# A change to a kernel

A Trainium2 kernel in raw Bass. Each change is traced through the code before it is run; then its result is given, and at the end why.

## The inputs

From the reference program:

~~~python
D_MODEL = 1024
BATCH = 1
SEQ = 512
DEPTH = 1
CHUNK = 64
N_LEFT_CHUNKS = 8
BAND = (N_LEFT_CHUNKS + 1) * CHUNK
ATT_HEADS = 8
ATT_HEAD_DIM = 64
D_ATT = ATT_HEADS * ATT_HEAD_DIM
D_CONV = D_MODEL // 2
CONV_WIDTH = 3
MAX_REL = 128
N_REL = 2 * MAX_REL + 1
EPS = 1e-6
NEG_BIG = -1e30
IN_SIZES = (D_ATT, D_ATT, D_ATT, D_ATT, D_CONV, D_CONV, D_CONV, D_CONV, D_MODEL, D_MODEL)
IN_COLS = sum(IN_SIZES)
IN_SPLITS = tuple(int(s) for s in np.cumsum(IN_SIZES)[:-1])
DEPTH_2 = 2
HEAD_DIM = 128
N_HEADS_A = 4
A_WIDTH = N_HEADS_A * HEAD_DIM
IDX_HEADS = 8
IDX_DIM = 64
IDX_TOPK_MAX = 256
N_HEADS_B = 4
GLA_DK = 64
GLA_DV = 128
GLA_GATE_RANK = 16
GLA_TAU = 16.0
B_WIDTH = N_HEADS_B * GLA_DV
N_HEADS_C = 8
C_WIDTH = N_HEADS_C * HEAD_DIM
SB_QBLOCK = 128
ROPE_THETA = 500000.0
ROPE_FRACTION = 4
D_FF = 4 * D_MODEL
N_EVEN = (DEPTH_2 + 1) // 2
N_ODD = DEPTH_2 // 2
AB_PROJ = sum(AB_SIZES)
_drawn_inputs = setup_inputs
def setup_inputs(seed=0):
    out = dict(first_inputs(seed))
    for name, value in second_inputs(seed + 1).items():
        if name != "x":
            out[name + "_2"] = value
    return out
def setup_inputs(seed=0):
    import zlib
    import numpy as np
    out = dict(_drawn_inputs(seed))
    spreads = {}
    factors = {'rel_bias': 4.642,
     'conv_b': 4.54,
     'gq_a_2': 8.0,
     'gk_a_2': 8.0,
     'b_gate_2': 2.978,
     'g_gla_2': 6.639,
     'gq_c_2': 8.0,
     'gk_c_2': 8.0}
    for name, (base, spread) in spreads.items():
        noise = np.random.default_rng([zlib.crc32(name.encode()), seed]).standard_normal(out[name].shape)
        drawn = base * np.exp(spread * noise) if base else spread * noise
        out[name] = __import__('jax').numpy.asarray(drawn.astype(out[name].dtype))
    for name, factor in factors.items():
        out[name] = (out[name] * factor).astype(out[name].dtype)
    return out
~~~

## The kernel

This version passes the check below. Parts that the changes do not touch are left out, as marked.

~~~python
from contextlib import ExitStack
import numpy as np
import concourse.bass as bass
from concourse import mybir
P = 128
S = 512
D = 1024
KC = D // P
NT = S // P
TW = 256
CH = 64
NCH = S // CH
# ... lines 13 to 17 left out
F = mybir.dt.float32
R = mybir.dt.float32r
# ... lines 20 to 45 left out
X, Y, V = ("C0", "C1"), ("C2", "AV"), ("ST", "SX")
ADDS, PRODUCTS = 12, 7
B11, B21, B12, B22 = range(4)
class Part:
    def __init__(self, f, p):
        self.f, self.p, self.g = f, p, 4 * f + p
        self.st = Step(FFN[f], p)
        self.first, self.last = p == 0, p == 3
# ... lines 54 to 59 left out
    def half(self, i, a):
        return self.halves + 2 * i + a + 1
    def added(self, i):
        n = (2, 2, 4, 6, 8, 10, 12)[i]
        return self.adds + n + (2 if self.last and i else 0)
class Step:
# ... lines 66 to 74 left out
    def slot(self, k):
        return (self.t0 + k) % 2
# ... lines 77 to 79 left out
    def bank(self, k):
# ... lines 81 to 83 left out
class Tally:
    def __init__(self, eng, sem):
        self.eng, self.sem, self.done, self.k, self.i, self.per = eng, sem, 0, 0, None, 0
    def loop(self, i, per):
        self.i, self.per, self.k = i, per, 0
    def end(self, n):
        assert self.k == self.per, (self.k, self.per)
        self.done, self.i, self.k = self.done + n * self.per, None, 0
# ... lines 92 to 99 left out
def build(nc, xT, wst, quart_d, par_d, wg_d, rb_d, small_d, mask_d, tab_d, tok_d, gain_d, twice_d, out):
    with ExitStack() as ctx:
# ... lines 102 to 105 left out
        raw = [sb(f"raw{s}", [P, KC, TW]) for s in range(2)]
        wh = [sb(f"wh{s}", [P, KC, TW], R) for s in range(2)]
        wl = [sb(f"wl{s}", [P, KC, TW], R) for s in range(2)]
# ... lines 109 to 113 left out
        mh, ml, oh, ol = ch, cl, nh, nl
        wide = sb("wide", [P, 16, S])
# ... lines 116 to 130 left out
        ps = {b: ctx.enter_context(nc.psum_tensor(f"ps_{b}", [P, S], F))
# ... lines 132 to 140 left out
        ROOT = (tmp[:, 5, :], tmp[:, 6, :], tmp[:, 7, :])
# ... lines 142 to 148 left out
        TOK = [tuple(tokn[:, 8 + 20 * n + 4 * j:12 + 20 * n + 4 * j] for j in range(5)) for n in range(2)]
# ... lines 150 to 165 left out
        w_hi, w_lo = sem("w_hi"), sem("w_lo")
        done = {b: sem(f"done_{b}") for b in ps}
# ... lines 168 to 176 left out
        half_hi, half_lo, half_done = sem("half_hi"), sem("half_lo"), sem("half_done")
# ... lines 178 to 180 left out
        second_hi, next_hi, acc_clear, acc_added = sem("second_hi"), sem("next_hi"), sem("acc_clear"), sem("acc_added")
# ... lines 182 to 186 left out
        third_hi, third_lo = sem("third_hi"), sem("third_lo")
        sq_whole, sq_low = sem("sq_whole"), sem("sq_low")
# ... lines 189 to 200 left out
        stored = sem("stored")
        def passed(eng, sem_, n):
            eng.wait_ge(sem_, n + 1)
        use, count = {}, {}
        def book(bank, key):
            use[key] = (bank, count.get(bank, 0))
            count[bank] = count.get(bank, 0) + 1
# ... lines 208 to 220 left out
        IDX = [(t, hh) for t in (1, 2, 3) for hh in range(8)]
# ... lines 222 to 227 left out
        for b, key in Z:
# ... lines 229 to 240 left out
        for p in range(2):
# ... lines 242 to 258 left out
            book("C2", ("gout", p, 1))
        book("C0", ("stat",))
        def book_group(prev, g):
            if prev in (10, 18):
# ... lines 263 to 270 stand in the diff
                book_turns(hd)
                book("AV", ("av", hd))
            for hd in (8 + 2 * g, 9 + 2 * g) if g is not None else ():
                book("ST", ("qT", hd))
                book("SX", ("kT", hd))
        for prev, g in ((None, 0), (8, 1), (10, None)):
            book_group(prev, g)
# ... lines 278 to 283 stand in the diff
        def stands(eng, st, k):
            passed(eng, moved[f"G{st.bank(k)}"], st.block_use(k) + 1)
        def ready(eng, key):
            b, n = use[key]
            passed(eng, done[b], n + 1)
        def release(ins, key):
            ins.then_inc(moved[use[key][0]], 1)
        def bank_of(key):
            return ps[use[key][0]]
        def state_bank(p, c):
            return ("state", p, c // 4 + 2 * (c % 2)), c // 2 % 2 * 256
        STAT, SQ = {}, {}
        nst = nsq = 0
        for key in ([("norm", 0), ("norm", 2), ("norm", 1)] + [("gla", p, j) for p in range(2) for j in range(2)]
                    + [("norm", 3), ("norm", 4)]
                    + [("qk", n) for n in range(8, 24)] + [("norm", 5)]):
# ... lines 300 to 311 left out
        HALVES = (((0, 0, 384), (1, 384, 384)), ((2, 768, 512),))
# ... lines 313 to 325 left out
        ring_hi, ring_lo = (flat(x).rearrange("p (s c n) -> p s c n", s=4, c=4) for x in (oh, ol))
        RING = (0, 1, 2, 3, 0, 2, 1)
        W_SUMMED = {3: 0, 4: 2, 2: 4, 5: 6}
# ... lines 329 to 334 stand in the diff
        @block.sync
        def _(sp):
            def load(slot, tile):
                sp.dma_start(raw[slot][:].rearrange("p k n -> p (k n)"),
                             wst[tile].rearrange("a p n -> (a p) n") if not isinstance(tile, int)
                             else wst[tile]).then_inc(raw_full[slot], 16)
# ... lines 341 to 345 left out
            for c in range(KC):
                s, j = 2 * c // KC, c % (KC // 2)
                sem_ = raw_full[s] if c in LAST else weight_in[c]
                sp.dma_start(wide_chunk(raw, c), wst[s][:, j * S:(j + 1) * S]).then_inc(sem_, 16)
                if c == 0:
                    sp.dma_start(h[:, 0, 0:TW], xT[0:P, 0:TW]).then_inc(x_half, 16)
                    sp.dma_start(h[:, 0, TW:S], xT[0:P, TW:S]).then_inc(h_in[0], 16)
                    continue
                sp.dma_start(h[:, c, :], xT[c * P:(c + 1) * P, :]).then_inc(h_in[c], 16)
            sp.wait_ge(w_lo, 1)
            load_half(0)
            load_half(1)
            sp.wait_ge(w_lo, 2)
# ... lines 359 to 398 left out
            def layer_loads(f):
# ... lines 400 to 408 left out
                for p in range(4):
# ... lines 410 to 414 left out
                    sp.wait_ge(half_lo, pt.half(2, 1))
                    load(t % 2, t)
                    if not pt.last:
                        sp.wait_ge(half_lo, pt.half(4, 1))
                        load_quarter(Part(f, p + 1), B12, b12)
                    sp.wait_ge(half_lo, pt.half(5, 1))
                    load((t + 1) % 2, t + 1)
                    if not pt.last:
                        sp.wait_ge(half_lo, pt.half(6, 1))
# ... lines 424 to 434 left out
            end = Part(1, 3)
            def store(b, n):
                sp.dma_start(out[b * P:(b + 1) * P, n * S:(n + 1) * S], accumulator(b, n)).then_inc(stored, 16)
            for i, t, n in ((0, 0, 0), (4, 1, 1), (5, 1, 0)):
# ... lines 439 to 448 stand in the diff
            booked = {}
            def take(key):
                b, n = use[key]
                assert booked.get(b, 0) == n, (key, booked.get(b, 0), n)
                booked[b] = n + 1
                passed(pe, moved[b], n)
# ... lines 455 to 457 left out
            def give_block(ins, st, k):
                ins.then_inc(done[f"G{st.bank(k)}"], 1)
            def need_tile(st, k):
                pe.wait_ge(w_lo, st.tile(k) + 1)
            def three(o, ah, al, bh, bl, first, last):
                mm(o, ah, bh, start=first, stop=False)
                mm(o, ah, bl, start=False, stop=False)
                return mm(o, al, bh, start=False, stop=last)
            def project(st, k, tile, col, xh, xl, chunks=range(KC), xoff=0, each=None, end=False):
                o = take_block(st, k)
                s = st.slot(tile)
                chunks = list(chunks)
# ... lines 470 to 475 left out
            def project_some(st, k, xh, xl, chunks, first, last):
                o = take_block(st, k) if first else ps[f"G{st.bank(k)}"]
                s, col = st.slot(k // 2), k % 2 * P
                for c in chunks:
                    ins = three(o[:], wh[s][:, c, col:col + P], wl[s][:, c, col:col + P], xh[:, c, :], xl[:, c, :],
                                first and c == chunks[0], last and c == chunks[-1])
                if last:
                    give_block(ins, st, k)
# ... lines 484 to 597 left out
            for c in range(KC):
# ... lines 599 to 604 left out
                for k, (b, key) in enumerate(Z):
                    col = slice(k * P, (k + 1) * P)
# ... lines 607 to 621 left out
            with pe.Fori(0, 4) as i:
                st = Step("mix1", i)
                qs, ks = tmp[:, 0, :], tmp[:, 1, :]
                def block_(k):
                    if k % 2 == 0:
                        need_tile(st, k // 2)
                    project(st, k, k // 2, k % 2 * P, nh, nl)
# ... lines 629 to 654 left out
                def av():
# ... lines 656 to 743 left out
            for p in range(2):
# ... lines 745 to 765 left out
                for k in range(6):
# ... lines 767 to 789 left out
                            last = nc.tensor.transpose(ps["C0"][:, t * P:(t + 1) * P], kd[:, t * P:(t + 1) * P], ident)
# ... lines 791 to 794 left out
                    if k == 4:
# ... lines 796 to 800 left out
                        for c in range(NCH - 1):
                            key, col = state_bank(p, c)
# ... lines 803 to 808 left out
                            if c in (2, 3, 5, 6):
                                last.then_inc(done[use[key][0]], 1)
# ... lines 811 to 822 left out
                for c in range(1, NCH):
                    for a in range(2):
                        key, rows = ("gout", p, a), slice(64 * a, 64 * a + 64)
                        last = mm(bank_of(key)[:, c * CH:(c + 1) * CH],
                                  states[rows, (c - 1) * 256 + a * P:(c - 1) * 256 + (a + 1) * P],
                                  qe[rows, c * CH:(c + 1) * CH], start=False, stop=c == NCH - 1,
# ... lines 829 to 838 stand in the diff
                before = Step(name, g - 1)
                qkbuf = [wide[:, 8 + n, :] for n in range(4)]
                vbuf = values_of(g - 1)
                def block_(k, tile, col, each=None):
                    if k % 2 == 0:
                        need_tile(st, tile)
                    if k < 4 and name == "stick":
                        project(st, k, tile, col, mh, ml, each=each)
                    else:
                        project_v(st, k, tile, k % 2, each=each, after=k - 2 if name == "stick" and g == 0 else None)
                def stat_at(n, key):
                    return lambda c: head_stat(key) if c == n else None
# ... lines 851 to 855 left out
                def upright(g, k):
# ... lines 857 to 864 left out
                    for a, key in enumerate(keys):
# ... lines 866 to 868 left out
                        if pair:
                            ins.then_inc(done[use[key][0]], 1)
                    if not pair:
                        ins.then_inc(q_turn, 1)
                def do_av(x, hh):
                    take(("av", hh))
                    stands(pe, before, 4)
                    stands(pe, before, 5)
                    for j in range(NT):
                        settled(pe, ("turn", hh, TBANK[j]))
                        if name == "stick":
                            if hh == 19:
                                pe.wait_ge(last_diag_set, j // 2 + 1)
                            else:
                                pe.wait_ge(diag_set, 2 * (hh - 12) + (j // 2 + 1))
                        last = mm(bank_of(("av", hh))[:, j * P:S], vbuf[:, j, x * P:(x + 1) * P],
                                  MIX_PT[side(hh)][:, TOFF[j]:TOFF[j] + (NT - j) * P], start=j == 0, stop=j == NT - 1)
                    last.then_inc(done[use[("av", hh)][0]], 1)
# ... lines 887 to 893 left out
                def do_turns(x):
                    turns(prev + x, need(prev + x))
# ... lines 896 to 900 left out
                if hd is None:
                    so_, standing, mixed = ahead
# ... lines 903 to 906 left out
                    if name == "stick":
                        pe.wait_ge(st_applied, STAT[("qk", 23)] + 1)
                        do_scores(1)
                    for c in standing[3:]:
                        mixed(c)
# ... lines 912 to 933 stand in the diff
                    if g:
                        upright(0, 2)
                        upright(0, 3)
                    block_(1, 0, P)
# ... lines 938 to 956 left out
                if first_blocks is not None:
                    first_blocks()
                    head_stat(("qk", qk0))
                    block_(4, 2, 0, stat_at(8, ("qk", qk0 + 1)))
                    block_(5, 2, P, stat_at(12, ("qk", qk0 + 2)))
                    return
                if name == "stick" and g == 1:
# ... lines 964 to 970 stand in the diff
                else:
                    block_(0, 0, 0)
                    block_(1, 0, P)
                    head_stat(("qk", qk0))
# ... lines 975 to 993 left out
            def OUT_CHUNK(hd):
                return hd - (8 if hd < 12 else 12)
# ... lines 996 to 1000 left out
            def mixed1(c):
                settled(pe, ("av", 12 + c))
            def rest_of_output(name):
                for k in range(2, 8):
# ... lines 1005 to 1013 stand in the diff
            for g in range(2):
                attention_group("dsa", g, 8 + 2 * g, 6 + 2 * g if g else None, 0, softmaxed)
            attention_group("dsa", 2, None, 10, 0, softmaxed,
                            ahead=(Step("outab", 0), [4, 5, 6, 7, 0, 1], mixed0))
            rest_of_output("outab")
            def up_block(pt, k, each=None):
                st, s, col = pt.st, pt.up_slot(k // 2), k % 2 * P
# ... lines 1021 to 1023 left out
                for c in range(KC):
                    if each is not None:
                        each(c)
                    ins = three(o[:], wh[s][:, c, col:col + P], wl[s][:, c, col:col + P], mh[:, c, :], ml[:, c, :],
                                c == 0, c == KC - 1)
                give_block(ins, st, k)
# ... lines 1030 to 1050 stand in the diff
                    if c % 2 == 0:
                        pe.wait_ge(half_lo, pt.half(i, c // 2))
                    need(c)
                    for b in range(2):
                        ins = chunk_(c, b)
                    if c % 2:
                        ins.then_inc(half_done, 1)
# ... lines 1058 to 1072 left out
            def first_turns():
                pt = Part(0, 3)
                pe.wait_ge(acc_added, pt.added(5))
                for f in range(4):
                    turn_back(f, BACK[f])
            def layer(f):
                for p in range(4):
                    pt = Part(f, p)
                    for k in range(8):
                        up_block(pt, k, fed_by((3, 5)[f]) if pt.first and k == 0 else None)
# ... lines 1083 to 1088 stand in the diff
                        pe.wait_ge(first_pair_lo, 4 * pt.g + c + 1)
                    def second_pair(c):
                        pe.wait_ge(second_pair_lo, 4 * pt.g + c + 1)
# ... lines 1092 to 1095 left out
                    if not pt.first:
                        pe.wait_ge(acc_added, pt.adds)
# ... lines 1098 to 1101 left out
                    pe.wait_ge(acc_added, pt.added(0))
                    product(pt, 2, X, False, second_pair)
                    product(pt, 3, Y, True, second_pair)
                    pe.wait_ge(acc_added, pt.added(2))
                    pe.wait_ge(s1_lo, pt.g + 1)
                    product(pt, 4, X, False, lambda c: None)
                    pe.wait_ge(acc_added, pt.added(3))
                    product(pt, 5, Y, False, last_pair)
                    pe.wait_ge(acc_added, pt.added(4))
                    product(pt, 6, X, False, last_pair, first_turns if pt.last and not f else lambda: None,
                            pt.last and f == 1)
            def first_stick_blocks():
                st, end = Step("stick", 0), Part(0, 3)
                def some(blocks, chunks):
                    for c in chunks:
                        pe.wait_ge(n_lo, 8 * LO_OF[4] + c + 1)
                        for k in blocks:
                            o, s, col = ps[EARLY.get(k, f"G{st.bank(k)}")], st.slot(k // 2), k % 2 * P
                            ins = three(o[:], wh[s][:, c, col:col + P], wl[s][:, c, col:col + P], mh[:, c, :], ml[:, c, :],
                                        c == 0, c == KC - 1)
                            if c == KC - 1:
                                give_block(ins, st, k)
# ... lines 1124 to 1140 stand in the diff
            for g in range(4):
                attention_group("stick", g, 12 + 2 * g, 10 + 2 * g if g else None, 8 + 4 * g,
                                broken, 4 * g, first_stick_blocks if g == 0 else None)
            attention_group("stick", 4, None, 18, 0, broken, 16,
# ... lines 1145 to 1148 left out
        def _(act):
            A = nc.scalar.activation
            chain = Tally(act, act_step)
            def split(st, k, kb=None):
                kb = 2 * k if kb is None else kb
                s = st.slot(k + 1)
                act.wait_ge(raw_full[s], st.tile_use(k + 1) * 16 + 16)
                passed(act, done["G1"], st.block_use(kb))
                A(wh[s][:], raw[s][:], ACT.Copy).then_inc(w_hi, 1)
            def split_halves(st, k):
# ... lines 1159 to 1161 left out
                A(wh[s][:, 0:4, :], raw[s][:, 0:4, :], ACT.Copy).then_inc(second_hi, 1)
                A(wh[s][:, 4:8, :], raw[s][:, 4:8, :], ACT.Copy).then_inc(w_hi, 1)
# ... lines 1164 to 1166 left out
            def copy_out(dst, st, k, scale=1.0, src=lambda o: o[:], bank=None):
                o = ready_block(st, k)
                o = o if bank is None else ps[bank]
                A(dst, src(o), ACT.Copy, scale=scale).then_inc(moved[f"G{st.bank(k)}"], 1)
# ... lines 1171 to 1176 left out
            def rsqrt(key, root=ROOT):
                y, y2, ms = root
                act.wait_ge(st_x, STAT[key] + 1)
                chain.step(A(y, ms, ACT.Ln))
                chain.step(A(y, y, ACT.Exp, scale=-0.5))
                A(y2, y, ACT.Square).then_inc(st_y, 1)
# ... lines 1183 to 1216 left out
            for c in range(KC):
                act.wait_ge(raw_full[2 * c // KC] if c in LAST else weight_in[c], 16)
                A(wide_chunk(wh, c), wide_chunk(raw, c), ACT.Copy).then_inc(w_hi if c in LAST else part_hi, 1)
                half = TW if c == 0 else 0
# ... lines 1221 to 1308 left out
            def out_projection(name, n):
                act.wait_ge(sq_used, STAT[("norm", n)])
                def part(i, whole=True):
# ... lines 1312 to 1338 left out
            def values_out(dst, st, k, half):
                o = ready_block(st, k)
                for a in range(2):
                    t = 2 * half + a
                    last = A(dst[:, a * TW:(a + 1) * TW], o[:, a * TW:(a + 1) * TW], ACT.Copy, scale=rt[:, t:t + 1])
                last.then_inc(moved[f"G{st.bank(k)}"], 1)
            def index_relu(n):
                t, _ = IDX[n]
# ... lines 1347 to 1409 left out
            def attention_group(name, g, hd, prev, qk0, soft):
                st = Step(name, g)
                def evac_qk(n, k):
                    if qk0 + n >= 10:
                        act.wait_ge(st_applied, STAT[("qk", qk0 + n - 2)] + 1)
                    copy_out(tmp[:, n % 2, :], st, k, bank=EARLY.get(k) if name == "stick" and g == 0 else None)
                    stands(act, st, k)
                    square(("qk", qk0 + n), tmp[:, n % 2, :])
                def weights(hh):
                    if soft:
                        exp_scores(hh, lambda t: 4 * hh + t + 1)
                        return
                    for banks in HALVES:
                        softplus(hh, banks)
                def softplus(hh, banks):
                    own = MIX_Sb[side(hh)]
                    for b, lo, w in banks:
                        ready(act, ("score", hh, b))
                        last = A(own[:, lo:lo + w], bank_of(("score", hh, b))[:, 0:w], ACT.Abs)
                    x = own[:, banks[0][1]:lo + w]
                    chain.step(last)
                    chain.step(A(x, x, ACT.Exp, scale=-1.0))
                    A(x, x, ACT.Ln, bias=1.0).then_inc(sp_log, 1)
                def exponential(hh, *halves):
                    if not soft:
                        for banks in halves or HALVES:
                            b, lo, w = banks[-1]
                            settled(act, ("score", hh, b))
                            x = MIX_Sb[side(hh)][:, banks[0][1]:lo + w]
                            A(x, x, ACT.Exp).then_inc(a_ready, 1)
                def turn(hh):
                    turned_out(hh)
                def raw_block(k):
# ... lines 1443 to 1449 left out
                    ss, whole = TOK[n % 2][0], sq[:, (SQ[("gla", 1, 0)] + n) % 2, :]
# ... lines 1451 to 1473 left out
                so_ = Step("outc", 0)
# ... lines 1475 to 1558 left out
                else:
                    split(st, 0)
                    weights(prev)
                    evac_qk(0, 0)
                    exponential(prev)
                evac_qk(1, 1)
                rsqrt(("qk", qk0))
# ... lines 1566 to 1582 stand in the diff
                    act.wait_ge(raw_full[s], so_.tile_use(1) * 16 + 16)
                    passed(act, done["G1"], so_.block_use(0))
                    A(wh[s][:, :KC // 2, :], raw[s][:, :KC // 2, :], ACT.Copy).then_inc(third_hi, 1)
                rsqrt(("qk", qk0 + 3))
# ... lines 1587 to 1590 left out
            def layer(f):
                for p in range(4):
                    pt = Part(f, p)
                    st, sources = pt.st, part_weights(pt)
                    def up_hi(j):
                        A(wh[pt.up_slot(j)][:], raw[st.slot(j)][:], ACT.Copy).then_inc(w_hi, 1)
# ... lines 1597 to 1603 left out
                    def free(i, a):
                        act.wait_ge(half_done, pt.half(i, a))
# ... lines 1606 to 1609 left out
                    def from_h(g):
                        act.wait_ge(h_turned, g + 1)
                        A(accumulator(g // 2, g % 2), ps[BANK_H[g % 4]][:], ACT.Copy).then_inc(acc_from_h, 1)
# ... lines 1613 to 1697 left out
        def _(pool):
# ... lines 1699 to 1742 left out
            def split(st, k):
                s = st.slot(k + 1)
                pool.wait_ge(w_hi, st.tile(k + 1) + 1)
                pool.wait_ge(w_lo, st.tile(k + 1))
                for c in range(KC):
                    ins = g.tensor_tensor(wl[s][:, c, :], raw[s][:, c, :], wh[s][:, c, :].bitcast(F), ALU.subtract)
                ins.then_inc(w_lo, 1)
# ... lines 1750 to 1874 left out
        def _(dve):
# ... lines 1876 to 1878 left out
            def split(st, k, kb=None):
                s = st.slot(k + 1)
                dve.wait_ge(w_hi, st.tile(k + 1) + 1)
                v.tensor_tensor(wl[s][:], raw[s][:], wh[s][:].bitcast(F), ALU.subtract).then_inc(w_lo, 1)
# ... lines 1883 to 1894 left out
            def moved_use(ins, key):
                ins.then_inc(moved[use[key][0]], 1)
                settled(dve, key)
# ... lines 1898 to 1915 left out
            def rsqrt(key, n, eps=None, meanwhile=lambda: None):
                mean_square(key, n, eps).then_inc(st_x, 1)
                meanwhile()
                step(newton(key, tmp[:, 5, :]))
                return tmp[:, 5, :]
# ... lines 1921 to 2012 left out
            with dve.Fori(0, 4) as i:
# ... lines 2014 to 2017 left out
                def col(base):
# ... lines 2019 to 2072 left out
            with dve.Fori(0, 2) as i:
                st = Step("join1", i)
                chain.loop(i, 8)
                for t in range(2):
                    for c in range(2):
# ... lines 2078 to 2083 left out
                        stt(out=fb[:, 0, :], in0=at(wide, 8), scalar=1.0, in1=ready_block(st, k),
                            op0=ALU.add, op1=ALU.mult).then_inc(moved[f"G{st.bank(k)}"], 1)
# ... lines 2086 to 2092 left out
                        stt(out=at(nl, 0), in0=fb[:, 0, :], scalar=0.5, in1=at(nh, 0).bitcast(F), op0=ALU.mult,
                            op1=ALU.subtract).then_inc(y_lo, 1)
                        dve.wait_ge(y_lo, i * 4 + (n + 1))
            chain.end(2)
            def residual(name, n):
                def part(i, whole=True):
                    st = Step(name, i)
                    for t in range(2):
                        if name == "outc" and t and not whole:
                            dve.wait_ge(w_lo, st.tile(2))
                        if t or whole:
                            split(st, t)
# ... lines 2105 to 2113 stand in the diff
                            low(n, i * 4 + k)
                if name == "out1":
                    with dve.Fori(0, 2) as i:
                        part(i)
# ... lines 2118 to 2257 left out
            for p in range(2):
# ... lines 2259 to 2279 left out
                for k in range(6):
# ... lines 2281 to 2287 left out
                    if k == 4:
                        select(*((2, 0, 0), (0, 0, 0))[p])
                        for c in range(NCH - 1):
                            key, col = state_bank(p, c)
# ... lines 2292 to 2333 left out
            def attention_group(name, g, hd, prev, qk0, soft):
                st = Step(name, g)
                def apply(n, meanwhile=lambda: None):
                    y = rsqrt(("qk", qk0 + n), P, far_eps, meanwhile)
                    stands(dve, st, n)
                    stt(out=wide[:, 8 + n, :], in0=tmp[:, n % 2, :], scalar=par[:, GKC:GKC + 1] if n % 2 else gq_scaled,
                        in1=y, op0=ALU.mult, op1=ALU.mult).then_inc(x_set, 1)
                    applied()
# ... lines 2342 to 2348 left out
                def roots(k):
                    n = 4 * g + k
                    _, ms, y0, y2, y = TOK[n % 2]
# ... lines 2352 to 2368 left out
                def weights(hh, whole=True, last=None, part=None):
                    Sb = MIX_Sb[side(hh)]
                    if soft:
                        for t in range(NT):
                            key = ("score", hh, CBANK[t])
                            w = (t + 1) * P
                            ready(dve, key)
                            ins = stt(out=Sb[:, OFF[t]:OFF[t] + w], in0=bank_of(key)[:, COFF[t]:COFF[t] + w],
                                      scalar=P ** -0.5, in1=idx[:, OFF[t]:OFF[t] + w], op0=ALU.mult, op1=ALU.add)
                            if t:
                                moved_use(ins, key)
                        if last is not None:
                            reciprocals(side(last), 4 * last + 4)
                        maxima(side(hh))
                        if whole:
                            reciprocals(side(hh), 4 * hh + 4)
                        return
                    for n, banks in enumerate(HALVES):
                        if part not in (None, n):
                            continue
                        dve.wait_ge(sp_log, 2 * (hh - 12) + n + 1)
                        for b, lo, w in banks:
                            last = stt(out=Sb[:, lo:lo + w], in0=bank_of(("score", hh, b))[:, 0:w], scalar=0.0,
                                       in1=Sb[:, lo:lo + w], op0=ALU.max, op1=ALU.add)
                        step(last)
                        for t in (3,) if n else (0, 1, 2):
                            back = slice(OFF[t], OFF[t] + (t + 1) * P)
                            last = v.tensor_tensor_scan(suffix[:, back][:, ::-1], extra[:, S - (t + 1) * P:S][:, ::-1],
                                                        Sb[:, back][:, ::-1], 0.0, ALU.mult, ALU.add)
                        step(last)
                        for b, lo, w in banks:
                            moved_use(tt(Sb[:, lo:lo + w], bank_of(("score", hh, b))[:, 0:w], suffix[:, lo:lo + w],
                                         ALU.subtract), ("score", hh, b))
# ... lines 2402 to 2407 left out
                if hd is None:
                    weights(prev, False)
                    weights(prev + 1, last=prev)
                    if soft:
                        dve.wait_ge(w_lo, TILE0["outab"] + 1)
# ... lines 2413 to 2423 left out
                if not soft and g == 0:
                    dve.wait_ge(sq_used, STAT[("norm", 4)] + 1)
                    ts(TOKEN_ROOT[2], ps["SX"][:, 0:NT], 1.0 / D, EPS, ALU.mult, ALU.add).then_inc(st_x, 1)
                    step(ts(far_eps, ps["ST"][:], EPS / D, EPS * EPS, ALU.mult, ALU.add))
                    applied()
                    newton(("norm", 4), rt, TOKEN_ROOT).then_inc(rt_set, 1)
                    s = st.slot(2)
# ... lines 2431 to 2437 stand in the diff
                    def weights_and_tile():
                        weights(hd)
                        split(Step("stick", 1), 0)
# ... lines 2441 to 2449 stand in the diff
                    apply(3, lambda: output(prev + 1))
                    return
                if prev is not None and (soft or g > 1):
# ... lines 2453 to 2504 left out
            def layer(f):
# ... lines 2506 to 2509 left out
                for p in range(4):
                    pt = Part(f, p)
                    st, sources = pt.st, part_weights(pt)
                    added = [pt.adds]
                    def subtract(hi, lo, x):
# ... lines 2515 to 2523 left out
                    def add_up(i, banks, t, n):
                        dve.wait_ge(half_done, pt.half(i, 1))
                        for b in range(2):
                            dve.wait_ge(half_done, pt.half(i, 1))
                            to = accumulator(2 * t + b, n)
# ... lines 2529 to 2531 left out
                    for k in range(8):
# ... lines 2533 to 2546 left out
                        if k % 2:
                            c = k // 2
                            dve.wait_ge(first_pair_hi, 4 * pt.g + c + 1)
                            subtract(ring_hi[:, 0:2, c, :], ring_lo[:, 0:2, c, :],
                                     wide[:, 2 * c:2 * c + 2, 0:TW]).then_inc(first_pair_lo, 1)
# ... lines 2552 to 2565 left out
                    subtract(ring_hi[:, 0, :, :], ring_lo[:, 0, :, :], s1).then_inc(s1_lo, 1)
# ... lines 2567 to 2576 left out
                                 ring_lo[:, 1:3, 2 * a:2 * a + 2, :].rearrange("p s c n -> p c s n"),
                                 wide[:, 4 * a + 1:4 * a + 4:2, :].rearrange("p c (s n) -> p c s n", s=2)).then_inc(s4_lo, 1)
                    half_of(5, 0)
# ... lines 2580 to 2593 stand in the diff
                    subtract(wh[s][:, 0:4, :], wl[s][:, 0:4, :], raw[t % 2][:, 0:4, :])
                    add_up(5, Y, 1, 0)
                    dve.wait_ge(w_hi, t + 1)
                    subtract(wh[s][:, 4:8, :], wl[s][:, 4:8, :], raw[t % 2][:, 4:8, :]).then_inc(w_lo, 1)
# ... lines 2598 to 2610 left out
                subtract(wh[1 - s][:, 4:8, :], wl[1 - s][:, 4:8, :], raw[1 - t % 2][:, 4:8, :]).then_inc(w_lo, 1)
# ... lines 2612 to 2632 left out
def weight_stream(x):
    w, parts = x["w_in"][0], []
    Q, K, V, ZA, GB, GC, U, ZC, GA, GG = (512 * n for n in (0, 1, 2, 3, 4, 5, 6, 7, 8, 10))
# ... lines 2636 to 2664 left out
    whole = tiles(np.concatenate(parts, 1))
    assert whole.shape[0] in (N_TILES, N_TILES - 1), whole.shape
    if whole.shape[0] < N_TILES:
        whole = np.concatenate([whole, np.zeros((1,) + whole.shape[1:], whole.dtype)], 0)
# ... lines 2669 to 2679 left out
def rotary(head):
    rot = head // 4
    half = rot // 2
# ... lines 2683 to 2692 left out
def constants():
    small = np.zeros((P, NSMALL), np.float32)
    ca, sa, _ = rotary(128)
# ... lines 2696 to 2700 left out
    earlier = (i < j).astype(np.float32)
# ... lines 2702 to 2727 left out
~~~

## The check

Each version is built for the chip and then run in the instruction-level simulator with its race detector on. The run must end, and the outputs must be finite and agree with the reference within bounds. A version can fail by a data race, a semaphore race, a deadlock, NaN or inf, wrong values, a read of memory that it has not written, or a refusal by the build. The simulator fills memory that was never written with NaN and refuses most reads of bytes that still belong to an earlier tile. The race detector takes semaphore waits and drains, with what follows from them, as order. Queue order serves between TensorE's matmuls and transposes, except in the row-tile case below; on another engine it does not order a compute instruction's write after an earlier compute instruction's read, whatever the distance. It also counts as data races, when nothing orders them, two engines on one PSUM bank and 32-partition quadrant, reads included; two matmuls from different row tiles of one tiling mode into one bank and quadrant; and two Pool instructions in which different Q7 cores both read or both write the same 16 partitions, the cores being counted from each operand's start partition. A wait on an engine's compute instruction covers its earlier compute instructions. Most reads of SBUF or PSUM bytes last written under another tensor's name are refused, padding included.

## Change 1, to the kernel above

~~~diff
--- before.py
+++ after.py
@@ -263,8 +263,8 @@
                 for hd in (prev, prev + 1):
                     book_scores(hd)
                     book_turns(hd)
-                for hd in (prev, prev + 1):
-                    book(("C0", "C1")[hd - prev], ("av", hd))
+                book("C0", ("av", prev))
+                book("C1" if prev == 10 else "ST", ("av", prev + 1))
                 return
             for hd in (prev, prev + 1) if prev is not None else ():
                 book_scores(hd)
@@ -278,6 +278,7 @@
         for prev in (12, 14, 16, 18):
             book_group(prev, None)
         book("C2", ("third",))
+        book("C1", ("fourth",))
         def settled(eng, key):
             b, n = use[key]
             passed(eng, moved[b], n + 1)
@@ -329,6 +330,7 @@
         BACK = ("C2", "AV", "SX", "ST", "C2", "AV", "SX", "ST")
         EARLY = {2: "C0", 3: "C1"}
         BANK_H = ("C0", "C1", "C2", "AV")
+        LAST_HALVES = ((slice(0, TW), None), (slice(TW, S), "SX"))
         def accumulator(b, n):
             return wide[:, 8 + 2 * b + n, :]
         block = ctx.enter_context(nc.Block())
@@ -439,10 +441,10 @@
                 sp.wait_ge(acc_added, end.added(i) + (0 if i else 2))
                 for b in (2 * t, 2 * t + 1):
                     store(b, n)
-            for b in range(2):
-                sp.wait_ge(acc_added, end.added(6) - 1 + b)
-                store(b, 1)
-            sp.wait_ge(stored, 16 * KC)
+            for n, (b, y) in enumerate(((0, slice(0, S)), (1, slice(0, TW)), (1, slice(TW, S)))):
+                sp.wait_ge(acc_added, end.added(6) - 1 + n)
+                sp.dma_start(out[b * P:(b + 1) * P, S + y.start:S + y.stop], accumulator(b, 1)[:, y]).then_inc(stored, 16)
+            sp.wait_ge(stored, 16 * (KC + 1))
         @block.tensor
         def _(pe):
             mm = nc.tensor.matmul
@@ -829,10 +831,11 @@
                                   skip_group_check=True)
                         if c == NCH - 1:
                             last.then_inc(done[use[key][0]], 1)
-            def third(st, chunks):
-                s, o = st.slot(1), bank_of(("third",))
+            def part_block(st, key, chunks):
+                s, o = st.slot(1), bank_of(key)
+                col = slice(0, P) if key == ("third",) else slice(P, 2 * P)
                 for c in chunks:
-                    ins = three(o[:], wh[s][:, c, 0:P], wl[s][:, c, 0:P], oh[:, c, :], ol[:, c, :], c == 0, c == KC - 1)
+                    ins = three(o[:], wh[s][:, c, col], wl[s][:, c, col], oh[:, c, :], ol[:, c, :], c == 0, c == KC - 1)
                 return ins
             def attention_group(name, g, hd, prev, qk0, need, set_at=0, first_blocks=None, ahead=None):
                 st = Step(name, g)
@@ -912,22 +915,35 @@
                     project_some(so_, 0, oh, ol, standing[3:], False, False)
                     if name == "dsa":
                         do_scores(1)
-                    early = 4 if name == "dsa" else 2
-                    project_some(so_, 1, oh, ol, standing[:early], True, False)
+                    c = OUT_CHUNK(prev)
+                    def both(c, last):
+                        mixed(c)
+                        for k in range(2):
+                            project_some(so_, k, oh, ol, [c], False, last)
+                    if name == "stick":
+                        project_some(so_, 1, oh, ol, standing, True, False)
+                        do_turns(0)
+                        pe.wait_ge(third_lo, 1)
+                        for key in (("third",), ("fourth",)):
+                            take(key)
+                            part_block(so_, key, range(KC // 2))
+                        do_turns(1)
+                        do_av(0, prev)
+                        do_av(1, prev + 1)
+                        need_tile(so_, 1)
+                        part_block(so_, ("third",), (4, 5))
+                        both(c, False)
+                        part_block(so_, ("fourth",), (4, 5))
+                        both(c + 1, True)
+                        return
+                    project_some(so_, 1, oh, ol, standing[:4], True, False)
                     do_turns(0)
-                    project_some(so_, 1, oh, ol, standing[early:], False, False)
-                    if name == "stick":
-                        take(("third",))
-                        pe.wait_ge(third_lo, 1)
-                        third(so_, range(KC // 2))
+                    project_some(so_, 1, oh, ol, standing[4:], False, False)
                     do_turns(1)
                     do_av(0, prev)
                     do_av(1, prev + 1)
-                    c = OUT_CHUNK(prev)
-                    for x in range(2):
-                        mixed(c + x)
-                        for k in range(2):
-                            project_some(so_, k, oh, ol, [c + x], False, x == 1)
+                    both(c, False)
+                    both(c + 1, True)
                     return
                 if name == "dsa":
                     block_(0, 0, 0, None if g else last_stats)
@@ -964,7 +980,7 @@
                     block_(0, 0, 0, stat_at(2, ("qk", qk0 - 1)))
                     block_(1, 0, P)
                     do_turns(0)
-                    block_(2, 1, 0, stat_at(1, ("qk", qk0)))
+                    block_(2, 1, 0, stat_at(3, ("qk", qk0)))
                     head_stat(("qk", qk0 + 1))
                     do_scores(1)
                     do_av(0, prev)
@@ -1005,9 +1021,10 @@
                     st = Step(name, k // 4)
                     if k % 2 == 0:
                         need_tile(st, k % 4 // 2)
-                    if name == "outc" and k == 2:
+                    if name == "outc" and k in (2, 3):
+                        key = (("third",), ("fourth",))[k - 2]
                         take_block(st, k)
-                        third(st, range(KC // 2, KC)).then_inc(done[use[("third",)][0]], 1)
+                        part_block(st, key, (6, 7)).then_inc(done[use[key][0]], 1)
                         pe.sem_inc(done[f"G{st.bank(k)}"], 1)
                     else:
                         project(st, k % 4, k % 4 // 2, k % 2 * P, oh, ol)
@@ -1030,21 +1047,23 @@
             def product(pt, i, banks, fresh, need, midway=lambda: None, by_block=False):
                 s = pt.product_slot(i)
                 bh, bl = product_weight(wh[s]), product_weight(wl[s])
-                def chunk_(c, b):
+                def chunk_(c, b, y=slice(0, S), bank=None):
                     x = slice(b * P, (b + 1) * P)
                     ah, al = ring_hi[:, RING[i], c, x], ring_lo[:, RING[i], c, x]
-                    o = ps[banks[b]][:]
-                    mm(o, ah, bh[:, c, :], start=fresh and c == 0, stop=False, skip_group_check=True)
-                    mm(o, ah, bl[:, c, :], start=False, stop=False, skip_group_check=True)
-                    return mm(o, al, bh[:, c, :], start=False, stop=c == 3, skip_group_check=True)
+                    o = ps[bank or banks[b]][:, y]
+                    mm(o, ah, bh[:, c, y], start=(fresh or bank is not None) and c == 0, stop=False, skip_group_check=True)
+                    mm(o, ah, bl[:, c, y], start=False, stop=False, skip_group_check=True)
+                    return mm(o, al, bh[:, c, y], start=False, stop=c == 3, skip_group_check=True)
                 if by_block:
-                    for b in range(2):
+                    for c in range(4):
+                        if c % 2 == 0:
+                            pe.wait_ge(half_lo, pt.half(i, c // 2))
+                        need(c)
+                        ins = chunk_(c, 0)
+                    ins.then_inc(half_done, 1)
+                    for y, bank in LAST_HALVES:
                         for c in range(4):
-                            if b == 0:
-                                if c % 2 == 0:
-                                    pe.wait_ge(half_lo, pt.half(i, c // 2))
-                                need(c)
-                            ins = chunk_(c, b)
+                            ins = chunk_(c, 1, y, bank)
                         ins.then_inc(half_done, 1)
                     return
                 for c in range(4):
@@ -1083,6 +1102,7 @@
                         if f and pt.first and k < 4:
                             if k == 0:
                                 settled(pe, ("third",))
+                                settled(pe, ("fourth",))
                             turn_h(2 * k)
                             turn_h(2 * k + 1)
                     def first_pair(c):
@@ -1124,17 +1144,18 @@
                 need_tile(st, 0)
                 take_block(st, 0)
                 take_block(st, 1)
-                some((0, 1), range(3))
+                some((0, 1), range(2))
                 pe.wait_ge(acc_added, end.added(6))
                 for f in range(4, KC):
                     pe.wait_ge(h_new, f - 3)
                     turn_back(f, BACK[f])
+                some((0, 1), (2,))
                 need_tile(st, 1)
                 some((2, 3), range(3))
                 some((0, 1, 2, 3), (3,))
-                some((0, 1), (4, 5))
+                some((0, 1), (4, 5, 6))
                 norm_and_token_stat(4)
-                some((0, 1), (6, 7))
+                some((0, 1), (7,))
                 some((2, 3), range(4, KC))
             layer(0)
             pe.wait_ge(masks_set, 1)
@@ -1566,17 +1587,27 @@
                 if g > 1:
                     turn(prev)
                 split(st, 1)
-                evac_qk(2, 2)
-                rsqrt(("qk", qk0 + 1))
-                if prev is not None:
+                if g == 1:
+                    softplus(prev + 1, HALVES[0])
+                    evac_qk(2, 2)
+                    softplus(prev + 1, HALVES[1])
+                    rsqrt(("qk", qk0 + 1))
+                    exponential(prev + 1, HALVES[0])
+                    evac_qk(3, 3)
+                    split(st, 2)
+                    exponential(prev + 1, HALVES[1])
+                    values_out(wide[:, 3, :], st, 4, 0)
+                    turn(prev + 1)
+                    rsqrt(("qk", qk0 + 2))
+                else:
+                    evac_qk(2, 2)
+                    rsqrt(("qk", qk0 + 1))
                     weights(prev + 1)
-                evac_qk(3, 3)
-                split(st, 2)
-                if prev is not None:
+                    evac_qk(3, 3)
+                    split(st, 2)
                     exponential(prev + 1)
-                values_out(wide[:, (3 if g % 2 else 12), :], st, 4, 0)
-                rsqrt(("qk", qk0 + 2))
-                if prev is not None:
+                    values_out(wide[:, (3 if g % 2 else 12), :], st, 4, 0)
+                    rsqrt(("qk", qk0 + 2))
                     turn(prev + 1)
                 values_out(wide[:, (4 if g % 2 else 13), :], st, 5, 1)
                 if not soft and g == 3:
@@ -2105,9 +2136,10 @@
                         for c in range(2):
                             k = 2 * t + c
                             hk = chunk(h, i * 4 + k)
-                            if name == "outc" and k == 2 and not whole:
-                                ready(dve, ("third",))
-                                moved_use(tt(hk, hk, bank_of(("third",))[:], ALU.add), ("third",))
+                            if name == "outc" and t and not whole:
+                                key = (("third",), ("fourth",))[c]
+                                ready(dve, key)
+                                moved_use(tt(hk, hk, bank_of(key)[:], ALU.add), key)
                                 dve.sem_inc(moved[f"G{st.bank(k)}"], 1)
                             else:
                                 moved_block(tt(hk, hk, ready_block(st, k), ALU.add), st, k)
@@ -2431,7 +2463,9 @@
                     dve.wait_ge(second_hi, 2)
                     tt(wl[s][:, 0:4, :], raw[s][:, 0:4, :], wh[s][:, 0:4, :].bitcast(F), ALU.subtract)
                     dve.wait_ge(w_hi, st.tile(2) + 1)
-                    tt(wl[s][:, 4:8, :], raw[s][:, 4:8, :], wh[s][:, 4:8, :].bitcast(F), ALU.subtract).then_inc(w_lo, 1)
+                    tt(wl[s][:, 4:6, :], raw[s][:, 4:6, :], wh[s][:, 4:6, :].bitcast(F), ALU.subtract)
+                    dve.wait_ge(sq_low, 1)
+                    tt(wl[s][:, 6:8, :], raw[s][:, 6:8, :], wh[s][:, 6:8, :].bitcast(F), ALU.subtract).then_inc(w_lo, 1)
                     apply(0)
                     apply(1, lambda: split(st, 2))
                     apply(2)
@@ -2441,9 +2475,12 @@
                     apply(3, weights_and_tile)
                     return
                 if not soft and g == 1:
+                    def tile_and_first_half():
+                        split(st, 1)
+                        weights(prev + 1, part=0)
                     apply(0)
-                    apply(1, lambda: split(st, 1))
-                    weights(prev + 1)
+                    apply(1, tile_and_first_half)
+                    weights(prev + 1, part=1)
                     output(prev)
                     split(st, 2)
                     apply(2)
@@ -2580,14 +2617,20 @@
                     add_up(3, Y, 1, 1)
                     half_of(5, 1)
                     half_of(6, 0)
+                    if f and pt.last:
+                        dve.wait_ge(half_done, pt.half(4, 1))
+                        to, (y, _) = accumulator(1, 1), LAST_HALVES[1]
+                        tt(to[:, y], to[:, y], ps[X[1]][:, y], ALU.add)
                     add_up(4, X, 1, 1)
                     half_of(6, 1)
                     if f and pt.last:
                         add_up(5, Y, 1, 0)
-                        for b in range(2):
-                            dve.wait_ge(half_done, pt.half(6, b))
-                            to = accumulator(b, 1)
-                            tt(to, to, ps[X[b]][:], ALU.add).then_inc(acc_added, 1)
+                        dve.wait_ge(half_done, pt.half(6, 0))
+                        tt(accumulator(0, 1), accumulator(0, 1), ps[X[0]][:], ALU.add).then_inc(acc_added, 1)
+                        for n, (y, bank) in enumerate(LAST_HALVES):
+                            dve.wait_ge(half_done, pt.half(6, 1) + n)
+                            to = accumulator(1, 1)[:, y]
+                            tt(to, to, ps[bank or X[1]][:, y], ALU.add).then_inc(acc_added, 1)
                         return
                     t, s = st.tile(4), pt.up_slot(11)
                     dve.wait_ge(next_hi, pt.g + 1)
~~~

### Trace

1. The hunks in order:
- Bookings: ("av", 19) moves from C1 to ST, and a new ("fourth",) is booked on C1.
- `LAST_HALVES` splits columns 0:256 and 256:512, the second with bank SX.
- SP: the last block's store is split in two; `stored` target becomes 16*9.
- PE: `third` becomes `part_block`; the stick tail is reordered; stat_at moves from chunk 1 to 3; `rest_of_output` takes k=2 and 3 from part blocks.
- PE `product` by_block: block 1 in halves, C1 then SX.
- PE layer: an extra settled on fourth.
- First stick blocks: the places of chunks 2 and 6 around the turn-backs and `norm_and_token_stat(4)` altered.
- ACT: the g==1 path is interleaved; the else branch drops `prev is not None`.
- DVE residual: fourth added in.
- DVE stick g=0: wl 4:8 is cut in two with a wait on `sq_low`.
- DVE g=1: weights split by part.
- DVE layer: a final add in three parts.

2. Bookings. Does `take(("fourth",))`, issued before `do_turns(1)`, trip `assert booked.get(b, 0) == n`? It would if turns of head 19 sat on C1. `book_group` books score 18, turn 18, score 19, turn 19, yet the printed tail issues `do_scores(1)` before `do_turns(0)`. If score 19 and turn 18 shared a bank and both were taken, that assertion would already fail. `book_turns` is left out, but scores and turns of head 18 on C0 to C2 would likely exclude those of head 19 from C1. Nothing printed puts head 19's turns there.

3. ST for av 19. `do_av(1, 19)` calls `take(("av", 19))`, which waits for earlier booked ST uses. An unbooked statistic in ST is covered by `pe.wait_ge(st_applied, STAT[("qk", 23)] + 1)` at the tail's head. Later PE use of ST follows `mixed(7)`, which is `settled(pe, ("av", 19))`. C1 is reused by `turn_h` after the new `settled(pe, ("fourth",))`. Closed.

4. Stick tail accumulation. Per key the chunks are 0..3, then (4,5), then (6,7) in `rest_of_output`: eight in all, start at c==0, stop at c==7. Columns are 0:128 and 128:256. Chunks 0..3 sit behind `third_lo`; its ACT side copies `wh[s][:, :KC // 2, :]`, all 256 columns. The matching wl line is left out. Chunks 4..7 sit behind `need_tile(so_, 1)`, and oh chunks 6 and 7 behind `both`.

5. Can `need_tile(so_, 1)`, now ahead of the end of blocks 0 and 1, hang? The printed gate for tile 1's slot is `passed(act, done["G1"], so_.block_use(0))`. `ready` uses n+1 for a finished use n while `take` uses n, so this gate counts only earlier steps' blocks, not block 1. The producer of tile 1's upper half is left out; no printed wait makes it depend on block 0 or 1.

6. `rest_of_output` k=3: `pe.sem_inc(done[f"G{st.bank(k)}"], 1)` now raises done["G1"], the count that frees weight slots. The Trainium skill (PSUM) says a sequencer increment may fire while the matmul is in flight. Can ACT overwrite tile 1's wh slot with outc tile 3 while fourth still reads tile 1? That copy belongs to the next residual step. DVE's add for k=3 waits `ready(dve, ("fourth",))`, whose increment is on the last matmul; `moved_use` then settles. If ACT has taken the square of block 3 first, the order follows. The ACT part body is left out, so this stays a residue, though the check states that a wait on an engine's compute instruction covers its earlier compute instructions. Block 1's own increment precedes, since `take_block` waits on its release.

7. Residual: k=2 reads C2, k=3 reads C1, each followed by `dve.sem_inc(moved[...])` after settling. G0 and G1 each receive one increment per block. Counts agree.

8. Last product. X holds product 4 when DVE adds C1[:, 256:512] into `accumulator(1, 1)`, after `half(4, 1)`. `add_up(4, X, 1, 1)` follows it, and PE product 6 waits `acc_added` at `added(4)`, which covers the earlier DVE read. Product 6 then adds to C0 whole, C1 left and, with start=True, SX right. The right half receives product 4's sum plus SX; the left half receives the accumulated C1. Is a term lost or doubled? The right columns of C1 get no product 6, so the sum is the same.

9. Banks there: DVE reads C0 after `half(6, 0)` while PE writes C1. DVE reads C1 left after `half(6, 1)` while PE writes SX. It reads SX after `half(6, 1) + 1`. No bank is shared. SX's earlier use as V precedes the waits on `added(2)` and later. The second DVE add to the right half follows the first through acc_added, PE and half_done.

10. Counts: half_done gets three increments, with targets half(6,0), +1 and +2. acc_added gets three, and SP waits added(6)-1, added(6), added(6)+1. Stores are six plus three, so 16*9. The left-half store overlaps only right-half writes.

11. ACT g==1: does dsa g=1 or a None `prev` reach it? `rsqrt(("qk", qk0))` runs just above, and STAT holds qk 8..23 only; dsa passes qk0=0, so dsa has left. Stick g=0 has tile 2 split through `second_hi`, which does not fit the shared `split(st, 1)`; its branch lies in omitted lines. So g is 1, 2 or 3 here, and prev is 12, 14 or 16.

12. ACT and DVE g=1, hd 14, prev 12. DVE: apply(0), then mean square of qk0+1, split tile 2, weights(13, part=0) waiting `sp_log` 3. ACT: rsqrt(qk0), split 1, softplus(13, HALVES[0]) raises 3. PE issues head_stat(qk0+1) before `do_scores(1)`, so both inputs exist. evac_qk(2) waits only apply(0). Then softplus raises 4, and rsqrt(qk0+1) finds its st_x already posted. exponential on half 0 needs part 0; evac 3 needs apply(1); exponential on half 1 needs part 1, which follows apply(1). No cycle appears. The suffix scratch inside `meanwhile` has a precedent: g=0 runs `weights(hd)` there. ACT's turn(13) now precedes rsqrt(qk0+2); the PE lines between are left out, with no visible dependence of turns 13 on apply(2).

13. Stick g=0: `dve.wait_ge(sq_low, 1)` stands after `sq_used` for norm 4. The increment is left out; a low square feeds a statistic, and the level is probably reached. The PE chunks for blocks 0 and 1 are 0,1,2,3,4,5,6,7, each once and in order; chunk 6 waits only on n_lo, not on the statistic.

14. Forecast: no certain fault appears. The riskiest access is fourth's read of tile 1's wh slot against its refill; the line that closes it is the DVE `ready(dve, key)` on done C1, should ACT wait for that block first. A hang at `need_tile(so_, 1)` or `sq_low` is the second risk. The version is expected to pass.

Verdict before the run: it passes the check (chance of passing: 71 in 100).

### Result

The version passed the check. It also gave the right result on a Trainium2 chip.

## Why change 1 passed

A near version failed with a data race:

~~~text
PsumBankConflict: PSUM bank conflict (core 0): DVE READ(ps_C1) and the earlier PE WRITE(ps_C1) both use PSUM bank 3, partitions 0-31, and nothing orders them: the earlier instruction is PE instruction #7295 and engine DVE is only synchronized with PE instructions through #7283.
Prior Instruction I-7951 :  PE Matmult out=[dt.float32@ps_C1_set+256:[[512, 128], [1, 256]]] in=[dt.float32r@wh0_set+1792:[[2048, 128], [1, 256]], dt.float32r@nl_set+1920:[[4096, 128], [1, 128]]] start_tensor_calc=False stop_tensor_calc=True tile_size=(128, 128) tile_position=(0, 0)  update:S[half_done]++1
[cut]
~~~

From that version to this one:

~~~diff
--- before.py
+++ after.py
@@ -331,4 +331,5 @@
         EARLY = {2: "C0", 3: "C1"}
         BANK_H = ("C0", "C1", "C2", "AV")
+        LAST_HALVES = ((slice(0, TW), None), (slice(TW, S), "SX"))
         def accumulator(b, n):
             return wide[:, 8 + 2 * b + n, :]
@@ -1047,9 +1048,9 @@
                 s = pt.product_slot(i)
                 bh, bl = product_weight(wh[s]), product_weight(wl[s])
-                def chunk_(c, b, y=slice(0, S)):
+                def chunk_(c, b, y=slice(0, S), bank=None):
                     x = slice(b * P, (b + 1) * P)
                     ah, al = ring_hi[:, RING[i], c, x], ring_lo[:, RING[i], c, x]
-                    o = ps[banks[b]][:, y]
-                    mm(o, ah, bh[:, c, y], start=fresh and c == 0, stop=False, skip_group_check=True)
+                    o = ps[bank or banks[b]][:, y]
+                    mm(o, ah, bh[:, c, y], start=(fresh or bank is not None) and c == 0, stop=False, skip_group_check=True)
                     mm(o, ah, bl[:, c, y], start=False, stop=False, skip_group_check=True)
                     return mm(o, al, bh[:, c, y], start=False, stop=c == 3, skip_group_check=True)
@@ -1061,7 +1062,7 @@
                         ins = chunk_(c, 0)
                     ins.then_inc(half_done, 1)
-                    for y in (slice(0, TW), slice(TW, S)):
+                    for y, bank in LAST_HALVES:
                         for c in range(4):
-                            ins = chunk_(c, 1, y)
+                            ins = chunk_(c, 1, y, bank)
                         ins.then_inc(half_done, 1)
                     return
@@ -2617,12 +2618,18 @@
                     half_of(5, 1)
                     half_of(6, 0)
+                    if f and pt.last:
+                        dve.wait_ge(half_done, pt.half(4, 1))
+                        to, (y, _) = accumulator(1, 1), LAST_HALVES[1]
+                        tt(to[:, y], to[:, y], ps[X[1]][:, y], ALU.add)
                     add_up(4, X, 1, 1)
                     half_of(6, 1)
                     if f and pt.last:
                         add_up(5, Y, 1, 0)
-                        for n, (b, y) in enumerate(((0, slice(0, S)), (1, slice(0, TW)), (1, slice(TW, S)))):
-                            dve.wait_ge(half_done, pt.half(6, 0) + n)
-                            to = accumulator(b, 1)[:, y]
-                            tt(to, to, ps[X[b]][:, y], ALU.add).then_inc(acc_added, 1)
+                        dve.wait_ge(half_done, pt.half(6, 0))
+                        tt(accumulator(0, 1), accumulator(0, 1), ps[X[0]][:], ALU.add).then_inc(acc_added, 1)
+                        for n, (y, bank) in enumerate(LAST_HALVES):
+                            dve.wait_ge(half_done, pt.half(6, 1) + n)
+                            to = accumulator(1, 1)[:, y]
+                            tt(to, to, ps[bank or X[1]][:, y], ALU.add).then_inc(acc_added, 1)
                         return
                     t, s = st.tile(4), pt.up_slot(11)
~~~

The place most easily broken is the last product's block 1, whose left half DVE drains while TensorE still computes the right half.

In the near version both halves went to `ps[banks[b]][:, y]`, so to C1. After the left half's `half_done` increment DVE read C1 while TensorE wrote its columns 256 on. The message names that pair: a DVE READ of ps_C1 and a matmul to `ps_C1_set+256`. DVE was synchronized through #7283; the conflicting matmul is #7295. The 12 after #7283, up to and including #7295, are the right half's four chunks of three matmuls. Disjoint columns do not help: the check, and the Trainium skill on PSUM, count bank and quadrant.

Here `LAST_HALVES = ((slice(0, TW), None), (slice(TW, S), "SX"))` sends the right half to SX, and `bank is not None` gives it a fresh start. The right columns of the sum that X holds through product 4 stay in C1, so DVE adds them to `accumulator(1, 1)` early, after `pt.half(4, 1)`. That add has no increment, but it precedes `add_up(4, X, 1, 1)` on DVE, and TensorE waits `pe.wait_ge(acc_added, pt.added(4))` before product 6. The final reads take C0, C1's left half and SX, each after its own increment, while TensorE writes another bank or has finished.

The trace in hindsight. Steps 8 and 9 decided it: they follow product 4's right half into `accumulator(1, 1)` and find no bank shared while DVE drains.

One phrase of step 12 is false. Step 12: "evac_qk(2) waits only apply(0)". `copy_out` also calls `ready_block(st, k)`, and `stands(act, st, k)` follows; no cycle comes of it.

Step 2 took scores to be on C0 to C2, and step 9 took SX's earlier use as V to be over; the deciding lines of both are left out. Steps 5, 6 and 13 rested on unprinted gates: the upper half of tile 1, ACT's refill order, and the `sq_low` increment ("probably"). The passed check settles that neither suspected hang nor the suspected overwrite occurs in this version.

To carry over. When a PSUM result is split so that one part is drained while the next is computed, check that the parts lie in different banks or quadrants, not merely different columns. If a part moves to a new bank, check that the old bank's partial sum for it is added once, before the bank is reused.
